# A change to a kernel

A Trainium2 kernel in raw Bass. Each change is traced through the code before it is run; then its result is given, and at the end why.

## The inputs

From the reference program:

~~~python
D_MODEL = 1024
BATCH = 1
SEQ = 2048
DEPTH = 2
DEC_BATCH = 8
DEC_SEQ = 16
PAST_LEN = 256
CHUNK = 64
N_A_LAYERS = DEPTH // 2
N_B_LAYERS = DEPTH - N_A_LAYERS
CONV_WIDTH = 3
D_CONV = D_MODEL
N_HEADS = 16
HEAD_DIM = 64
D_ATTN = N_HEADS * HEAD_DIM
Q_BLOCK = 128
EPS = 1e-6
kernel_name = "yoco_shortconv_stickbreaking_step"
_drawn_inputs = setup_inputs
def setup_inputs(seed: int = 0) -> dict:
    key = jax.random.key(seed)
    ks = jax.random.split(key, 20)
    f32 = jnp.float32
    nrm = lambda k, shape, s: jax.random.normal(k, shape, f32) * s
    return {
        "x_prompt": nrm(ks[0], (BATCH, SEQ, D_MODEL), 1.0),
        "x_sample": nrm(ks[1], (DEC_BATCH, DEC_SEQ, D_MODEL), 1.0),
        "state_conv": nrm(ks[2], (N_A_LAYERS, DEC_BATCH, CONV_WIDTH - 1, D_CONV), 1.0),
        "cache_k": nrm(ks[3], (DEC_BATCH, PAST_LEN, N_HEADS, HEAD_DIM), 1.0),
        "cache_v": nrm(ks[4], (DEC_BATCH, PAST_LEN, N_HEADS, HEAD_DIM), 1.0),
        "a_norm_pre": 1.0 + nrm(ks[5], (N_A_LAYERS, D_MODEL), 0.02),
        "a_w_in": nrm(ks[6], (N_A_LAYERS, D_MODEL, 4 * D_CONV), D_MODEL ** -0.5),
        "a_conv_w": nrm(ks[7], (N_A_LAYERS, CONV_WIDTH, D_CONV), CONV_WIDTH ** -0.5),
        "a_w_out": nrm(ks[8], (N_A_LAYERS, D_CONV, D_MODEL), D_CONV ** -0.5),
        "a_norm_post": 1.0 + nrm(ks[9], (N_A_LAYERS, D_MODEL), 0.02),
        "kv_norm": 1.0 + nrm(ks[10], (D_MODEL,), 0.02),
        "w_k": nrm(ks[11], (D_MODEL, D_ATTN), D_MODEL ** -0.5),
        "w_v": nrm(ks[12], (D_MODEL, D_ATTN), D_MODEL ** -0.5),
        "b_norm_pre": 1.0 + nrm(ks[13], (N_B_LAYERS, D_MODEL), 0.02),
        "b_w_in": nrm(ks[14], (N_B_LAYERS, D_MODEL, 2 * D_ATTN), D_MODEL ** -0.5),
        "b_w_out": nrm(ks[15], (N_B_LAYERS, D_ATTN, D_MODEL), D_ATTN ** -0.5),
        "b_norm_post": 1.0 + nrm(ks[16], (N_B_LAYERS, D_MODEL), 0.02),
    }
def setup_inputs(seed=0):
    import zlib
    import numpy as np
    out = dict(_drawn_inputs(seed))
    spreads = {}
    factors = {'a_norm_post': 3.278, 'kv_norm': 2.886, 'b_norm_pre': 4.149, 'b_norm_post': 4.945}
    for name, (base, spread) in spreads.items():
        noise = np.random.default_rng([zlib.crc32(name.encode()), seed]).standard_normal(out[name].shape)
        drawn = base * np.exp(spread * noise) if base else spread * noise
        out[name] = __import__('jax').numpy.asarray(drawn.astype(out[name].dtype))
    for name, factor in factors.items():
        out[name] = (out[name] * factor).astype(out[name].dtype)
    return out
~~~

## The kernel

This version passes the check below. Parts that the changes do not touch are left out, as marked.

~~~python
import concourse.bass as bass
from concourse import mybir
from contextlib import ExitStack
import numpy as np
F32 = mybir.dt.float32
F32R = mybir.dt.float32r
ALU = mybir.AluOpType
ACT = mybir.ActivationFunctionType
P = 128
D = 1024
KT = D // P
SEQ = 2048
NB, NQ = 8, 16
T = SEQ + NB * NQ
NT = T // P
PAST = 256
H, HD = 16, 64
# ... lines 18 to 23 left out
QT = SEQ // P
QG = 4
# ... lines 26 to 29 left out
def token_tiles(eng, first, second, third=nothing):
# ... lines 31 to 48 left out
def apart(eng, passed):
    eng.sem_inc(passed, 1)
def make_tools(nc, ctx):
    def sb(name, shape, dt=F32):
        return ctx.enter_context(nc.sbuf_tensor(name, shape, dt))
    def pb(name, shape):
        return ctx.enter_context(nc.psum_tensor(name, shape, F32))
    sems = []
    def sem(name):
        sems.append(nc.alloc_semaphore(name))
        return sems[-1]
# ... lines 60 to 63 left out
    def sem2(name, n=2):
        return [sem(f"{name}{i}") for i in range(n)]
# ... lines 66 to 68 left out
        sb, pb, sem, sem2 = make_tools(nc, ctx)
# ... lines 70 to 81 left out
        block = ctx.enter_context(nc.Block())
        @block.sync
        def _(sp):
            def load(j, s):
                sp.wait_ge(xs_ready[s], j)
                if is_sample(j, s):
                    src = x_sample
                else:
                    src = x_prompt[bass.ds((2 * j + s) * P, P), :]
                sp.dma_start(x_in[:, s, :], src).then_inc(x_loaded[s], 16)
            token_tiles(sp, load, nothing)
        @block.scalar
        def _(act):
            act.wait_ge(eps_set, 1)
            def sums(j, s):
                act.wait_ge(x_loaded[s], 16 * (j + 1))
                act.wait_ge(rstd_ready[s], j)
                act.activation(junk[:, :], x_in[:, s, :], ACT.Square,
                               accum_out=ss[:, s:s + 1]).then_inc(squared[s], 1)
                act.wait_ge(squared[s], j + 1)
                act.activation(std[:, s:s + 1], ss[:, s:s + 1], ACT.Sqrt, scale=1.0 / D,
                               bias=epsb[:, :]).then_inc(std_ready[s], 1)
            def high(j, s):
                act.wait_ge(turned[s], j + 1)
                act.activation(xh[:, :, bass.ds((2 * j + s) * P, P)], ps[:, s, :, :],
                               ACT.Copy).then_inc(hi_done[s], 1)
            token_tiles(act, sums, high)
        @block.vector
        def _(dve):
            dve.memset(epsb[:, :], EPS).then_inc(eps_set, 1)
            def scale(j, s):
                dve.wait_ge(std_ready[s], j + 1)
                dve.reciprocal(rstd[:, s:s + 1], std[:, s:s + 1]).then_inc(rstd_ready[s], 1)
                dve.wait_ge(rstd_ready[s], j + 1)
                dve.wait_ge(turned[s], j)
                dve.tensor_scalar(xs[:, s, :], x_in[:, s, :], rstd[:, s:s + 1], None,
                                  ALU.mult).then_inc(xs_ready[s], 1)
            def low(j, s):
                at = bass.ds((2 * j + s) * P, P)
                dve.wait_ge(hi_done[s], j + 1)
                dve.tensor_tensor(xl[:, :, at], ps[:, s, :, :], xh[:, :, at].bitcast(F32),
                                  ALU.subtract).then_inc(lo_done[s], 1)
            token_tiles(dve, scale, low)
        @block.tensor
        def _(pe):
            def turn(j, s):
                pe.wait_ge(xs_ready[s], j + 1)
                pe.wait_ge(lo_done[s], j)
                for kt in range(KT):
                    mm = pe.transpose(ps[:, s, kt, :], xs[:, s, kt * P:(kt + 1) * P], ident[:, :])
                mm.then_inc(turned[s], 1)
            token_tiles(pe, turn, nothing)
# ... lines 134 to 151 left out
    for kt in range(KT):
# ... lines 153 to 155 left out
        mm = pe.matmul(out, w_l[:, kt, :], x_h[:, kt, r], start=False, stop=(kt == KT - 1))
    return mm
def phase_conv(nc, w_in, a_gain, conv_w, state_conv, ident, xh, xl, y_t, conv_p, conv_s):
    with ExitStack() as ctx:
        sb, pb, sem, sem2 = make_tools(nc, ctx)
# ... lines 161 to 180 left out
        consts, st_turned, st_ready, zeroed = sem("c_consts"), sem("c_st_turned"), sem("c_st_ready"), sem("c_zeroed")
# ... lines 182 to 186 left out
        block = ctx.enter_context(nc.Block())
        C, HH, Z, B = range(4)
# ... lines 189 to 192 left out
        def _(sp):
            sp.dma_start(gain[:, :], a_gain.rearrange("(kt p) -> p kt", p=P),
                         allow_slow_non_contiguous=True).then_inc(consts, 16)
            sp.dma_start(st_rows[:, :], state_conv).then_inc(consts, 16)
            for w in range(CW):
                sp.dma_start(cw_all[:, :, w], conv_w[w, :].rearrange("(c p) -> p c", p=P),
                             allow_slow_non_contiguous=True).then_inc(consts, 16)
            with sp.Fori(0, KT) as c:
                sp.wait_ge(evac[B], NG * (c + 2))
                sp.dma_start(y_t[bass.ds(c * P, P), :], sz[:, :]).then_inc(y_stored, 16)
            sp.wait_ge(e_rows, 2)
            sp.dma_start(conv_p, edge_rows[0:2, :]).then_inc(e_stored, 16)
            sp.dma_start(conv_s, edge_rows[2:2 + NB * 2, :]).then_inc(e_stored, 16)
            sp.wait_ge(y_stored, 16 * KT)
            sp.wait_ge(e_stored, 32)
        @block.gpsimd
        def _(pool):
            weight_stream(pool, KT, [(lambda c, b=b: w_v[:, :, b, c, :], gain[:, :]) for b in blocks],
                          (consts, 16 * (2 + CW)), raw, wh, wl, raw_loaded, scaled, hi_ready, w_ready, mm_done, passed)
# ... lines 212 to 298 left out
def phase_out(nc, tag, parts, w_out, post_gain, x_prompt, x_sample, ident, out_prompt, out_sample, x32):
    with ExitStack() as ctx:
        sb, pb, sem, sem2 = make_tools(nc, ctx)
# ... lines 302 to 318 left out
        pt = pb(tag + "pt", [P, 2, KT, P])
# ... lines 320 to 327 left out
        block = ctx.enter_context(nc.Block())
# ... lines 329 to 332 left out
        def _(sp):
# ... lines 334 to 338 left out
            def load(j, s):
# ... lines 340 to 344 left out
                src = x_sample if is_sample(j, s) else x_prompt[bass.ds((2 * j + s) * P, P), :]
# ... lines 346 to 348 left out
        def _(pool):
            def store(j, s):
                pool.wait_ge(summed[s], j + 1)
                apart(pool, passed)
                dst = out_sample if is_sample(j, s) else out_prompt[bass.ds((2 * j + s) * P, P), :]
                pool.dma_start(dst, xn[:, s, :]).then_inc(stored[s], 16)
            token_tiles(pool, nothing, store)
            pool.wait_ge(stored[0], 16 * (NT // 2 + 1))
            pool.wait_ge(stored[1], 16 * (NT // 2))
        @block.scalar
        def _(act):
# ... lines 360 to 362 left out
            def split(j, s):
                if n_in == 1:
                    act.wait_ge(y_loaded[s], 16 * (j + 1))
                else:
                    act.wait_ge(y_whole[s], j + 1)
                act.wait_ge(mm_done[s], j)
                act.activation(yh[s][:, :, :], y_in[:, s, 0, :, :], ACT.Copy).then_inc(y_hi[s], 1)
# ... lines 370 to 389 left out
        def _(dve):
# ... lines 391 to 395 left out
            def split(j, s):
                y = y_in[:, s, 0, :, :]
                if n_in == 3:
                    dve.wait_ge(y_loaded[s], 16 * n_in * (j + 1))
                    dve.tensor_tensor(y, y, y_in[:, s, 1, :, :], ALU.add).then_inc(y_sum[s], 1)
                    dve.wait_ge(y_sum[s], j + 1)
                    dve.tensor_tensor(y, y, y_in[:, s, 2, :, :], ALU.mult).then_inc(y_whole[s], 1)
                dve.wait_ge(y_hi[s], j + 1)
                dve.tensor_tensor(yl[s][:, :, :], y, yh[s][:, :, :].bitcast(F32),
                                  ALU.subtract).then_inc(y_lo[s], 1)
# ... lines 406 to 424 left out
        def _(pe):
            pe.wait_ge(w_lo, KT)
            def multiply(j, s):
                pe.wait_ge(y_lo[s], j + 1)
                pe.wait_ge(normed[s], j)
                for n in range(2):
                    r = slice(n * 512, (n + 1) * 512)
                    for kt in range(KT):
# ... lines 433 to 435 left out
                        mm = pe.matmul(o, yl[s][:, kt, :], wh[:, kt, r], start=False, stop=(kt == KT - 1))
                mm.then_inc(mm_done[s], 1)
            def turn(j, s):
                if x32 is not None:
                    pe.wait_ge(scaled, 2 * j + s + 1)
                    pe.wait_ge(kept[s], j)
                    for kt in range(KT):
                        mm = pe.transpose(pt[:, s, kt, :], xs[:, kt * P:(kt + 1) * P], ident[:, :])
                    mm.then_inc(turned[s], 1)
            token_tiles(pe, multiply, turn)
def phase_qkvz(nc, w_k, w_v, w_qz, kv_gain, b_gain, ident, x32, xl, qh_t, ql_t, kh_t, kl_t, sz_t,
               k_prompt, v_prompt, k_sample, v_sample):
    with ExitStack() as ctx:
        sb, pb, sem, sem2 = make_tools(nc, ctx)
# ... lines 450 to 455 left out
        hi = sb("q_hi", [P, 2, 512], F32R)
        lo = sb("q_lo", [P, 2, 512], F32R)
        full = sb("q_full", [P, 2, 512])
        gate = sb("q_gate", [P, 2, 512])
        rows = sb("q_rows", [P, 2, 4, P])
        pg = [pb(f"q_pg{g}", [P, 512]) for g in range(NG)]
        pt = pb("q_pt", [P, 2, 4, P])
# ... lines 463 to 470 left out
        block = ctx.enter_context(nc.Block())
        K, V, Q, Z = range(4)
# ... lines 473 to 481 left out
        def _(sp):
# ... lines 483 to 485 left out
            def rows_out(c, m, g):
# ... lines 487 to 492 left out
                cols = bass.ds(c * P, P)
# ... lines 494 to 499 left out
            with sp.Fori(0, KT) as c:
                at = bass.ds(c * P, P)
# ... lines 502 to 522 left out
        def _(pool):
            order = [(lambda c: k_v[:, :, c, :], g_kv[:, :]), (lambda c: v_v[:, :, c, :], g_kv[:, :]),
                     (lambda c: qz_v[:, :, 0, c, :], g_b[:, :]), (lambda c: qz_v[:, :, 1, c, :], g_b[:, :])]
            weight_stream(pool, KT, order, (consts, 32), raw, wh, wl, raw_loaded, scaled, hi_ready, w_ready, mm_done, passed)
        @block.tensor
        def _(pe):
            pe.wait_ge(x_lo, NG)
            def turn(c, m, g):
# ... lines 531 to 533 left out
                for i in range(GROUPS[g][1] // P):
                    mm = pe.transpose(pt[:, s, i, :], full[:, s, i * P:(i + 1) * P], ident[:, :])
# ... lines 536 to 543 left out
            with pe.Fori(0, KT) as c:
                for m in range(4):
                    s = m % 2
                    pe.wait_ge(w_ready[s], 2 * c + m // 2 + 1)
                    for g, (a, n) in enumerate(GROUPS):
                        bank_read(c, m, g)
                        mm = project(pe, pg[g][:, 0:n], wh[s], wl[s], xh, xl, a, n)
# ... lines 551 to 562 left out
        def _(act):
# ... lines 564 to 586 left out
        def _(dve):
# ... lines 588 to 605 left out
Z_W = 1024
ORDER = list(reversed(range(NGQ)))
PIECES = [(i, p, min(p + Z_W, (i + 1) * P)) for g in ORDER for i in range(QG * g, QG * (g + 1))
          for p in reversed(range(0, (i + 1) * P, Z_W))]
BLOCKS = [(g, kb) for g in ORDER for kb in range(QG * (g + 1))]
# ... lines 611 to 614 left out
def tile_uses(i):
    last = max(n for n, x in enumerate(PIECES) if x[0] == i)
    return piece_uses(last) + 1
LEAD = 10000
ON_PE, ON_ACT, ON_DVE = -1, 0, 1
def cycle(behind):
# ... lines 621 to 623 left out
    for n in range(N_PIECE):
        turn, k = divmod(n + behind, N_PIECE)
        at = starts[k] + total * turn - LEAD
        items.append((at + total * (at < 0), "score", n, int(at < 0)))
    return [x[1:] for x in sorted(items)]
def phase_attend(nc, qh_t, ql_t, kh_t, kl_t, v_prompt, ident, identr, maskr, oa_t, ob_t):
    with ExitStack() as ctx:
        sb, pb, sem, sem2 = make_tools(nc, ctx)
# ... lines 632 to 634 left out
        v_in = sb("a_v_in", [P, 2, QT, HD])
        v2 = [sb(f"a_v{s}", [P, QT, 2, HD], F32R) for s in range(2)]
        a = [sb(f"a_a{g}", [P, QG, QG * P * (g + 1)]) for g in range(NGQ)]
        keep = sb("a_keep", [P, 2, SEQ])
        prod = sb("a_prod", [P, 2, SEQ + 1])
        ath = [sb(f"a_ath{s}", [P, QG * P], F32R) for s in range(4)]
        atl = [sb(f"a_atl{s}", [P, QG * P], F32R) for s in range(4)]
        o_sb = sb("a_o", [P, 2, QG * P])
        pz = pb("a_pz", [P, 2, Z_W])
        pt = pb("a_pt", [P, 2, QG * P])
        po = pb("a_po", [P, 2, QG * P])
        passed, passed_sp = sem("a_passed"), sem("a_passed_sp")
        qk_loaded, v_loaded = sem2("a_qk_loaded"), sem2("a_v_loaded")
        v_hi, v_ready = sem2("a_v_hi"), sem2("a_v_ready")
        z_ready, z_used = sem2("a_z_ready"), sem2("a_z_used")
        scanned, weighted, one_set = sem2("a_scanned"), sem2("a_weighted"), sem("a_one_set")
        t_ready, at_hi, at_ready, av_done = (sem2("a_t_ready"), sem2("a_at_hi", 4), sem2("a_at_ready", 4),
                                             sem2("a_av_done", 4))
        o_read, o_stored = sem2("a_o_read"), sem2("a_o_stored")
        block = ctx.enter_context(nc.Block())
# ... lines 655 to 660 left out
        def all_heads(eng, behind, score, value=nothing, tail=nothing):
# ... lines 662 to 684 left out
        def _(sp):
            def load(pr, hh):
                rows = bass.ds((2 * pr + hh) * HD, HD)
# ... lines 688 to 690 left out
            def load_v(pr, hh):
                cols = bass.ds((2 * pr + hh) * HD, HD)
                sp.dma_start(v_in[:, hh, :, :], v_prompt[:, cols].rearrange("(b p) d -> p b d", p=P))\
                  .then_inc(v_loaded[hh], 16)
            def pair(pr, last):
                for hh in range(2):
                    for g in ORDER:
                        sp.wait_ge(o_read[g % 2], group_uses(pr, hh, g) + 1)
                        apart(sp, passed_sp)
                        rows, at = bass.ds((2 * pr + hh) * HD, HD), slice(g * QG * P, (g + 1) * QG * P)
                        sp.dma_start(oa_t[rows, at], o_sb[0:HD, g % 2, :]).then_inc(o_stored[g % 2], 16)
                        sp.dma_start(ob_t[rows, at], o_sb[HD:P, g % 2, :]).then_inc(o_stored[g % 2], 16)
                        if g == NGQ - 1 and not last:
                            sp.wait_ge(z_ready[1], per_z * (2 * pr + hh + 1))
# ... lines 705 to 714 left out
            for s in range(2):
                sp.wait_ge(o_stored[s], 32 * H * NGQ // 2)
        @block.tensor
        def _(pe):
            def score(pr, hh, n):
# ... lines 720 to 723 left out
                pe.wait_ge(z_used[s], (2 * pr + hh) * per_z + n // 2)
                for r0 in range(p0, p1, 512):
                    r1 = min(r0 + 512, p1)
                    o = pz[:, s, r0 - p0:r1 - p0]
                    lhs = q2[hh][:, i * P:(i + 1) * P]
# ... lines 729 to 732 left out
                    mm = pe.matmul(o, lhs, kl2[hh][:, r0:r1], start=False, stop=True)
                mm.then_inc(z_ready[s], 1)
            def multiply(pr, hh, b):
                g, kb = BLOCKS[b]
                c0, s = max(0, kb - QG * g) * P, b % 4
                if kb == 0:
                    pe.wait_ge(o_read[g % 2], group_uses(pr, hh, g))
                pe.wait_ge(at_ready[s], (2 * pr + hh) * per_at + b // 4 + 1)
                o = po[:, g % 2, c0:QG * P]
                last = kb == QG * (g + 1) - 1
                pe.matmul(o, v2[hh][:, kb, :, :], ath[s][:, c0:], start=(kb == 0), stop=False,
                          skip_group_check=True)
                pe.matmul(o, v2[hh][:, kb, :, :], atl[s][:, c0:], start=False, stop=last,
                          skip_group_check=True).then_inc(av_done[s], 1)
            def value(pr, hh, b):
                g, kb = BLOCKS[b]
                if b == 0:
                    pe.wait_ge(v_ready[hh], pr + 1)
                if kb == 0:
                    for i in (QG * g + 2, QG * g + 3):
                        pe.wait_ge(weighted[i % 2], (2 * pr + hh) * per_i + tile_uses(i))
                pe.wait_ge(at_ready[(b - 2) % 4], (2 * pr + hh) * per_at + (b - 2) // 4 + 1)
                for i in range(max(kb, QG * g), QG * (g + 1)):
                    q = i - QG * g
                    mm = pe.transpose(pt[:, b % 2, q * P:(q + 1) * P], a[g][:, q, kb * P:(kb + 1) * P],
                                      ident[:, :])
                mm.then_inc(t_ready[b % 2], 1)
# ... lines 760 to 767 left out
            all_heads(pe, ON_PE, score, value, tail)
        @block.scalar
        def _(act):
            def score(pr, hh, n):
                i, p0, p1 = PIECES[n]
                s, g = n % 2, i // QG
                if p1 == (i + 1) * P:
                    if ("score", n, 1) in cycle(ON_ACT) and not (isinstance(pr, int) and pr == 0 and hh == 0):
                        act.wait_ge(av_done[3], (2 * pr + hh - 1) * per_at + group_end[g])
                    act.wait_ge(scanned[i % 2], (2 * pr + hh) * per_i + piece_uses(n))
                act.wait_ge(z_ready[s], (2 * pr + hh) * per_z + n // 2 + 1)
                act.activation(a[g][:, i % QG, p0:p1], pz[:, s, 0:p1 - p0], ACT.Sigmoid, scale=SCALE)
                act.activation(keep[:, i % 2, p0:p1], pz[:, s, 0:p1 - p0], ACT.Sigmoid,
                               scale=-SCALE).then_inc(z_used[s], 1)
            def value(pr, hh, b):
                g, kb = BLOCKS[b]
                c0, s = max(0, kb - QG * g) * P, b % 4
                act.wait_ge(t_ready[b % 2], (2 * pr + hh) * (N_BLOCK // 2) + b // 2 + 1)
                act.wait_ge(av_done[s], (2 * pr + hh) * per_at + b // 4)
                act.activation(ath[s][:, c0:], pt[:, b % 2, c0:], ACT.Copy).then_inc(at_hi[s], 1)
            def tail(pr, hh, g):
                act.wait_ge(av_done[3], (2 * pr + hh) * per_at + group_end[g])
                act.wait_ge(o_stored[g % 2], 32 * (group_uses(pr, hh, g)))
                act.activation(o_sb[:, g % 2, :], po[:, g % 2, :], ACT.Copy).then_inc(o_read[g % 2], 1)
            all_heads(act, ON_ACT, score, value, tail)
        def weight(eng, pr, hh, n):
            i, p0, p1 = PIECES[n]
            s, at = i % 2, SEQ - (i + 1) * P
            piece = a[i // QG][:, i % QG, p0:p1]
            eng.wait_ge(scanned[s], (2 * pr + hh) * per_i + piece_uses(n) + 1)
            eng.tensor_tensor(piece, piece, prod[:, s, at + p0 + 1:at + p1 + 1], ALU.mult).then_inc(weighted[s], 1)
        @block.vector
        def _(dve):
            def score(pr, hh, n):
                i, p0, p1 = PIECES[n]
                s, at = i % 2, SEQ - (i + 1) * P
                dve.wait_ge(z_used[n % 2], (2 * pr + hh) * per_z + n // 2 + 1)
                if p1 == (i + 1) * P:
                    dve.wait_ge(weighted[s], (2 * pr + hh) * per_i + piece_uses(n))
                    start = 1.0
                else:
                    dve.wait_ge(scanned[s], (2 * pr + hh) * per_i + piece_uses(n))
                    start = prod[:, s, at + p1:at + p1 + 1]
                back = keep[:, s, p0:p1][:, ::-1]
                dve.tensor_tensor_scan(prod[:, s, at + p0:at + p1][:, ::-1], back, back, start,
                                       ALU.mult, ALU.bypass).then_inc(scanned[s], 1)
                if i % QG not in POOL_TILES:
                    weight(dve, pr, hh, n)
            def value(pr, hh, b):
                g, kb = BLOCKS[b]
                c0, s = max(0, kb - QG * g) * P, b % 4
                dve.wait_ge(at_hi[s], (2 * pr + hh) * per_at + b // 4 + 1)
                dve.tensor_tensor(atl[s][:, c0:], pt[:, b % 2, c0:], ath[s][:, c0:].bitcast(F32),
                                  ALU.subtract).then_inc(at_ready[s], 1)
            dve.memset(prod[:, :, SEQ:SEQ + 1], 1.0).then_inc(one_set, 1)
            dve.wait_ge(one_set, 1)
            all_heads(dve, ON_DVE, score, value)
        @block.gpsimd
        def _(pool):
            def score(pr, hh, n):
                if PIECES[n][0] % QG in POOL_TILES:
                    weight(pool, pr, hh, n)
            def split_v(pr, hh):
                pool.wait_ge(v_loaded[hh], 16 * (pr + 1))
                apart(pool, passed)
                pool.tensor_copy(v2[hh][:, :, 0, :], v_in[:, hh, :, :]).then_inc(v_hi[hh], 1)
                pool.wait_ge(v_hi[hh], pr + 1)
                pool.tensor_tensor(v2[hh][:, :, 1, :], v_in[:, hh, :, :], v2[hh][:, :, 0, :].bitcast(F32),
                                   ALU.subtract).then_inc(v_ready[hh], 1)
            def value(pr, hh, b):
                if b == N_BLOCK // 2:
                    if hh == 0:
                        pool.wait_ge(av_done[3], (2 * pr) * per_at)
                        split_v(pr, 1)
                    elif not (isinstance(pr, int) and pr == NPAIR - 1):
                        pool.wait_ge(av_done[3], (2 * pr + 1) * per_at)
                        split_v(pr + 1, 0)
# ... lines 845 to 1028 stand in the diff
    flat = lambda ap: ap.rearrange("b t d -> (b t) d")
    heads = lambda ap: ap.rearrange("b t h d -> (b t) (h d)")
    xp, xsm, yp, ysm = flat(x_prompt), flat(x_sample), flat(y_prompt), flat(y_sample)
    kp, vp, ks, vs = heads(k_prompt), heads(v_prompt), heads(k_sample), heads(v_sample)
    def scratch(name, shape):
        return nc.dram_tensor(name, shape, F32, kind="Internal").ap()
    y_t, qh_t, ql_t, kh_t, kl_t, sz_t, oa_t, ob_t = (
        scratch(n, [D, T]) for n in ("y_t", "qh_t", "ql_t", "kh_t", "kl_t", "sz_t", "oa_t", "ob_t"))
    x1 = scratch("x1", [T, D])
    with ExitStack() as ctx:
        sb, pb, sem, sem2 = make_tools(nc, ctx)
        ident = sb("ident", [P, P])
        mask = sb("mask", [P, P])
        mask_s = sb("mask_s", [P, NQ])
        identr = sb("identr", [P, P], F32R)
        maskr = sb("maskr", [P, P], F32R)
        mask_sr = sb("mask_sr", [P, NQ], F32R)
        loaded, rounded = sem("k_loaded"), sem("k_rounded")
        with nc.Block() as block:
            @block.sync
            def _(sp):
                for dst, src in ((ident, ident_in), (mask, mask_in), (mask_s, mask_s_in)):
                    sp.dma_start(dst[:, :], src).then_inc(loaded, 16)
            @block.vector
            def _(dve):
                dve.wait_ge(loaded, 48)
                for dst, src in ((identr, ident), (maskr, mask), (mask_sr, mask_s)):
                    dve.tensor_copy(dst[:, :], src[:, :]).then_inc(rounded, 1)
                dve.wait_ge(rounded, 3)
        with ExitStack() as act_ctx:
            slab_at = (nc.sbuf_base + 31) // 32 * 32
            act_ctx.enter_context(nc.sbuf_tensor("slab", [P, KT * T], F32))
            at_slab = lambda name, dt: nc.alloc_sbuf_tensor_at(name, [P, KT, T], dt, offset=slab_at)
            with nc.sbuf_tensor("a_xh", [P, KT, T], F32R) as xh:
                xl = at_slab("a_xl", F32R)
                phase_norm_in(nc, xp, xsm, ident, xh, xl)
                phase_conv(nc, a_w_in[0], a_norm_pre[0], a_conv_w[0], state_conv[0].rearrange("b w d -> (b w) d"),
                           ident, xh, xl, y_t, conv_p[0, 0], conv_s[0].rearrange("b w d -> (b w) d"))
            x32 = at_slab("b_x32", F32)
            phase_out(nc, "f_", [y_t], a_w_out[0], a_norm_post[0], xp, xsm, ident,
                      x1[0:SEQ, :], x1[SEQ:T, :], x32)
            phase_qkvz(nc, w_k, w_v, b_w_in[0], kv_norm, b_norm_pre[0], ident, x32, at_slab("b_xl", F32R),
                       qh_t, ql_t, kh_t, kl_t, sz_t, kp, vp, ks, vs)
        phase_attend(nc, qh_t, ql_t, kh_t, kl_t, vp, ident, identr, maskr, oa_t, ob_t)
        phase_attend_sample(nc, qh_t, ql_t, kh_t, kl_t, cache_k.rearrange("b t h d -> b t (h d)"),
                            cache_v.rearrange("b t h d -> b t (h d)"), vs, ident, identr, mask_sr, oa_t, ob_t)
        phase_out(nc, "g_", [oa_t, ob_t, sz_t], b_w_out[0], b_norm_post[0], x1[0:SEQ, :], x1[SEQ:T, :], ident,
                  yp, ysm, None)
_INS = ["x_prompt", "x_sample", "state_conv", "cache_k", "cache_v", "a_norm_pre", "a_w_in", "a_conv_w",
        "a_w_out", "a_norm_post", "kv_norm", "w_k", "w_v", "b_norm_pre", "b_w_in", "b_w_out", "b_norm_post"]
_OUTS = [(1, SEQ, D), (NB, NQ, D), (1, 1, 2, D), (1, NB, 2, D), (1, SEQ, H, HD), (1, SEQ, H, HD),
         (NB, NQ, H, HD), (NB, NQ, H, HD)]
def kernel(**inputs):
    import concourse.bacc as bacc
    from concourse.bass_utils import run_bass_kernel_spmd
    nc = bacc.Bacc("TRN2", target_bir_lowering=False, num_devices=1)
    arrays = {name: np.ascontiguousarray(inputs[name]) for name in _INS}
    arrays["ident"] = np.eye(P, dtype=np.float32)
    arrays["mask"] = np.where(np.arange(P)[None, :] >= np.arange(P)[:, None], MASKED, 0.0).astype(np.float32)
    arrays["mask_s"] = np.where(np.arange(NQ)[None, :] >= np.arange(P)[:, None] % NQ, MASKED, 0.0)\
# ... lines 1089 to 1094 left out
~~~

## The check

Each version is built for the chip and then run in the instruction-level simulator with its race detector on. The run must end, and the outputs must be finite and agree with the reference within bounds. A version can fail by a data race, a semaphore race, a deadlock, NaN or inf, wrong values, a read of memory that it has not written, or a refusal by the build. The simulator fills memory that was never written with NaN and refuses most reads of bytes that still belong to an earlier tile. The race detector takes semaphore waits and drains, with what follows from them, as order. Queue order serves between TensorE's matmuls and transposes, except in the row-tile case below; on another engine it does not order a compute instruction's write after an earlier compute instruction's read, whatever the distance. It also counts as data races, when nothing orders them, two engines on one PSUM bank and 32-partition quadrant, reads included; two matmuls from different row tiles of one tiling mode into one bank and quadrant; and two Pool instructions in which different Q7 cores both read or both write the same 16 partitions, the cores being counted from each operand's start partition. A wait on an engine's compute instruction covers its earlier compute instructions. Most reads of SBUF or PSUM bytes last written under another tensor's name are refused, padding included.

## Change 1, to the kernel above

~~~diff
--- before.py
+++ after.py
@@ -845,184 +845,278 @@
             split_v(0, 0)
             pool.wait_ge(one_set, 1)
             all_heads(pool, ON_DVE, score, value)
+def stream_order(eng, keys, values, score, weigh, finish):
+    def steps(j, s, last, more):
+        score(j, s)
+        if last is not None:
+            finish(*last)
+        if more is not None:
+            keys(*more)
+        weigh(j, s)
+        if more is not None:
+            values(*more)
+    keys(0, 0)
+    values(0, 0)
+    steps(0, 0, None, (0, 1))
+    with eng.Fori(0, NB // 2 - 1) as j:
+        steps(j, 1, (j, 0), (j + 1, 0))
+        steps(j + 1, 0, (j, 1), (j + 1, 1))
+    steps(NB // 2 - 1, 1, (NB // 2 - 1, 0), None)
+    finish(NB // 2 - 1, 1)
+def wait_past(eng, sem, count):
+    if not (isinstance(count, int) and count <= 0):
+        eng.wait_ge(sem, count)
 def phase_attend_sample(nc, qh_t, ql_t, kh_t, kl_t, cache_k, cache_v, v_sample, ident, identr, mask_r,
                         oa_t, ob_t):
     with ExitStack() as ctx:
         sb, pb, sem, sem2 = make_tools(nc, ctx)
-        NK, HH, KB = PAST + NQ, H // 2, PAST // P
-        q_all = sb("s_q", [P, H, P])
-        knh = sb("s_knh", [P, H, P], F32R)
-        knl = sb("s_knl", [P, H, P], F32R)
-        q_pad = [sb(f"s_q_pad{s}", [P, HH * (P + NQ)], F32R) for s in range(2)]
-        k_in = sb("s_k_in", [P, KB, H, 2, HD])
-        v_in = sb("s_v_in", [P, KB, D])
-        vn_in = sb("s_vn_in", [NQ, D])
-        kth = sb("s_kth", [P, H, PAST], F32R)
-        ktl = sb("s_ktl", [P, H, PAST], F32R)
-        v2 = sb("s_v2", [P, KB, H, 2, HD], F32R)
-        vn2 = sb("s_vn2", [NQ, H, 2, HD], F32R)
+        NK, KB = PAST + NQ, PAST // P
+        HP = KT // 2
+        W = HP * P
+        PAD = P + 2 * NQ
+        qh, ql, knh, knl = (sb(f"s_{n}", [P, KT, P]) for n in ("qh", "ql", "knh", "knl"))
+        pad_h = [sb(f"s_pad_h{s}", [P, 2, HP * PAD], F32R) for s in range(2)]
+        pad_l = [sb(f"s_pad_l{s}", [P, 2, HP * PAD], F32R) for s in range(2)]
+        k_in = [sb(f"s_k_in{s}", [P, KB, D]) for s in range(2)]
+        v_in = [sb(f"s_v_in{s}", [P, KB, D]) for s in range(2)]
+        vn_in = [sb(f"s_vn_in{s}", [NQ, D]) for s in range(2)]
+        kth = [sb(f"s_kth{s}", [P, KT, NK], F32R) for s in range(2)]
+        ktl = [sb(f"s_ktl{s}", [P, KT, NK], F32R) for s in range(2)]
+        vh = [sb(f"s_vh{s}", [P, KB, D], F32R) for s in range(2)]
+        vl = [sb(f"s_vl{s}", [P, KB, D], F32R) for s in range(2)]
+        vnh = [sb(f"s_vnh{s}", [NQ, D], F32R) for s in range(2)]
+        vnl = [sb(f"s_vnl{s}", [NQ, D], F32R) for s in range(2)]
         a = sb("s_a", [P, 2, NK])
         keep = sb("s_keep", [P, 2, NK])
         prod = sb("s_prod", [P, 2, NK + 1])
-        ath = [sb(f"s_ath{s}", [P, KB + 1, P], F32R) for s in range(2)]
-        atl = [sb(f"s_atl{s}", [P, KB + 1, P], F32R) for s in range(2)]
-        o_sb = sb("s_o", [P, H, P])
+        ath = [sb(f"s_ath{f}", [P, KB + 1, P], F32R) for f in range(2)]
+        atl = [sb(f"s_atl{f}", [P, KB + 1, P], F32R) for f in range(2)]
+        own = sb("s_own", [P, 2, P])
+        o_t = sb("s_o_t", [P, KT, P])
+        none = sb("s_none", [P, KT, P])
         pz = pb("s_pz", [P, 2, 512])
-        pt = pb("s_pt", [P, 2, 4, P])
-        po = pb("s_po", [P, H, P])
-        loaded, k_loaded, v_loaded = sem("s_loaded"), sem("s_k_loaded"), sem("s_v_loaded")
-        zeroed, q_set = sem("s_zeroed"), sem2("s_q_set")
+        pk = pb("s_pk", [P, 2, 4, P])
+        pa = pb("s_pa", [P, 2, 4, P])
+        po = pb("s_po", [P, 2, W])
+        loaded, cleared = sem("s_loaded"), sem("s_cleared")
+        k_loaded, v_loaded = sem2("s_k_loaded"), sem2("s_v_loaded")
+        small, ahead = sem("s_small"), sem("s_ahead")
         k_turned, k_hi, k_lo = sem2("s_k_turned"), sem2("s_k_hi"), sem2("s_k_lo")
         v_hi, v_lo = sem("s_v_hi"), sem("s_v_lo")
+        vn_hi, vn_lo = sem("s_vn_hi"), sem("s_vn_lo")
         z_ready, z_used, scanned, weighted = sem2("s_z_ready"), sem2("s_z_used"), sem2("s_scanned"), sem2("s_weighted")
         a_turned, at_hi, at_lo, av_done = sem2("s_a_turned"), sem2("s_at_hi"), sem2("s_at_lo"), sem2("s_av_done")
-        o_read, o_stored = sem("s_o_read"), sem("s_o_stored")
+        picked, o_turned, o_read = sem2("s_picked"), sem2("s_o_turned"), sem2("s_o_read")
+        o_stored = sem("s_o_stored")
         block = ctx.enter_context(nc.Block())
-        NROUND = KB * H // 4
+        NROUND = KB * KT // 4
+        RS = NROUND // 2
         new = slice(SEQ, T)
-        head_major = lambda ap: ap[:, new].rearrange("(h d) t -> d h t", d=HD)
+        feature_major = lambda ap: ap[:, new].rearrange("(kt p) t -> p kt t", p=P)
         @block.sync
         def _(sp):
-            for dst, top, bottom in ((q_all, qh_t, ql_t), (knh, kh_t, kh_t), (knl, kl_t, kl_t)):
-                for part, src in ((slice(0, HD), top), (slice(HD, P), bottom)):
-                    d = dst[part, :, :] if dst is q_all else dst[part, :, :].bitcast(F32)
-                    sp.dma_start(d, head_major(src)).then_inc(loaded, 16)
-            with sp.Fori(0, NB) as b:
-                sp.wait_ge(k_turned[1], NROUND // 2 * b)
-                for twin in range(2):
-                    for kb in range(KB):
-                        sp.dma_start(k_in[:, kb, :, twin, :],
-                                     cache_k[b, kb * P:(kb + 1) * P, :].rearrange("p (h d) -> p h d", d=HD))\
-                          .then_inc(k_loaded, 16)
-                sp.wait_ge(v_lo, 2 * b)
-                sp.dma_start(v_in[:, :, :], cache_v[b, :, :].rearrange("(kb p) n -> p kb n", p=P))\
-                  .then_inc(v_loaded, 16)
-                sp.dma_start(vn_in[:, :], v_sample[bass.ds(b * NQ, NQ), :]).then_inc(v_loaded, 16)
-            sp.wait_ge(o_read, 4)
-            for part, dst in ((slice(0, HD), oa_t), (slice(HD, P), ob_t)):
-                sp.dma_start(head_major(dst), o_sb[part, :, :]).then_inc(o_stored, 16)
+            def fetch(j, s):
+                b = 2 * j + s
+                for r in range(2):
+                    wait_past(sp, k_turned[r], RS * (b - 1))
+                for kb in range(KB):
+                    sp.dma_start(k_in[s][:, kb, :], cache_k[b, kb * P:(kb + 1) * P, :]).then_inc(k_loaded[s], 16)
+                wait_past(sp, v_lo, b - 1)
+                wait_past(sp, vn_lo, b - 1)
+                for kb in range(KB):
+                    sp.dma_start(v_in[s][:, kb, :], cache_v[b, kb * P:(kb + 1) * P, :]).then_inc(v_loaded[s], 16)
+                sp.dma_start(vn_in[s][:, :], v_sample[bass.ds(b * NQ, NQ), :]).then_inc(v_loaded[s], 16)
+            for dst, src in ((qh, qh_t), (ql, ql_t), (knh, kh_t), (knl, kl_t)):
+                sp.dma_start(dst[:, :, :], feature_major(src)).then_inc(loaded, 16)
+            fetch(0, 0)
+            fetch(0, 1)
+            with sp.Fori(1, NB // 2) as j:
+                fetch(j, 0)
+                fetch(j, 1)
+            sp.wait_ge(cleared, 6)
+            sp.dma_start(feature_major(ob_t), none[:, :, :]).then_inc(o_stored, 16)
+            for f in range(2):
+                sp.wait_ge(o_read[f], 2 * NB)
+            sp.dma_start(feature_major(oa_t), o_t[:, :, :]).then_inc(o_stored, 16)
             sp.wait_ge(o_stored, 32)
+        @block.gpsimd
+        def _(pool):
+            def keys(j, s):
+                b = 2 * j + s
+                at = bass.ds(b * NQ, NQ)
+                wait_past(pool, z_ready[1], b - 1)
+                wait_past(pool, vn_lo, b)
+                apart(pool, ahead)
+                for top in range(2):
+                    rows = slice(top * HD, (top + 1) * HD)
+                    for pad, q in ((pad_h[s], qh), (pad_l[s], ql)):
+                        pool.tensor_copy(pad[rows, :, :].rearrange("p f (i r) -> p f i r", r=PAD)
+                                         [:, :, :, top * NQ:(top + 1) * NQ],
+                                         q[rows, :, at].rearrange("p (f i) t -> p f i t", f=2))\
+                            .then_inc(small, 1)
+                    pool.wait_ge(small, 6 * b + 2 * (top + 1))
+                    apart(pool, ahead)
+                for dst, src in ((kth[s], knh), (ktl[s], knl)):
+                    pool.tensor_copy(dst[:, :, PAST:NK], src[:, :, at]).then_inc(small, 1)
+            def values(j, s):
+                b = 2 * j + s
+                pool.wait_ge(v_loaded[s], 16 * (KB + 1) * (j + 1))
+                wait_past(pool, av_done[1], b - 1)
+                pool.wait_ge(small, 6 * (b + 1))
+                apart(pool, ahead)
+                pool.tensor_copy(vnh[s][:, :], vn_in[s][:, :]).then_inc(vn_hi, 1)
+                pool.wait_ge(vn_hi, b + 1)
+                pool.tensor_tensor(vnl[s][:, :], vn_in[s][:, :], vnh[s][:, :].bitcast(F32), ALU.subtract)\
+                    .then_inc(vn_lo, 1)
+            for s in range(2):
+                for pad in (pad_h[s], pad_l[s]):
+                    pool.memset(pad[:, :, :].bitcast(F32), 0.0).then_inc(cleared, 1)
+            pool.memset(none[:, :, :], 0.0).then_inc(cleared, 1)
+            pool.memset(prod[:, :, NK:NK + 1], 1.0).then_inc(cleared, 1)
+            pool.wait_ge(cleared, 6)
+            pool.wait_ge(loaded, 64)
+            stream_order(pool, keys, values, nothing, nothing, nothing)
         @block.tensor
         def _(pe):
-            pe.wait_ge(loaded, 96)
-            with pe.Fori(0, NB) as b:
-                pe.wait_ge(k_loaded, 32 * KB * (b + 1))
+            def keys(j, s):
+                b = 2 * j + s
+                pe.wait_ge(k_loaded[s], 16 * KB * (j + 1))
                 for r in range(NROUND):
-                    s, kb = r % 2, r // (H // 4)
-                    pe.wait_ge(k_lo[s], NROUND // 2 * b + r // 2)
-                    if r < 2:
-                        pe.wait_ge(at_lo[s], 2 * b)
+                    slot, kb, i0 = r % 2, r // 2, 4 * (r % 2)
+                    wait_past(pe, k_lo[slot], RS * b + r // 2)
                     for i in range(4):
-                        h = (4 * r + i) % H
-                        mm = pe.transpose(pt[:, s, i, :], k_in[:, kb, h, :, :], ident[:, :])
-                    mm.then_inc(k_turned[s], 1)
+                        at = slice((i0 + i) * P, (i0 + i + 1) * P)
+                        mm = pe.transpose(pk[:, slot, i, :], k_in[s][:, kb, at], ident[:, :])
+                    mm.then_inc(k_turned[slot], 1)
+            def score(j, s):
+                b = 2 * j + s
+                pe.wait_ge(small, 6 * (b + 1))
+                for r in range(2):
+                    pe.wait_ge(k_lo[r], RS * (b + 1))
                 for f in range(2):
-                    pe.wait_ge(q_set[f], b + 1)
-                    pe.wait_ge(z_used[f], b)
-                    for s in range(2):
-                        pe.wait_ge(k_lo[s], NROUND // 2 * (b + 1))
-                    lhs = [q_pad[f][:, j * P:(j + 1) * P] for j in range(HH)]
-                    for j in range(HH):
-                        o = pz[:, f, 0:PAST]
-                        pe.matmul(o, lhs[j], kth[:, HH * f + j, :], start=(j == 0), stop=False)
-                        pe.matmul(o, lhs[j], ktl[:, HH * f + j, :], start=False, stop=(j == HH - 1))
-                    for j in range(HH):
-                        o = pz[:, f, PAST:NK]
-                        at = bass.ds(b * NQ, NQ)
-                        pe.matmul(o, lhs[j], knh[:, HH * f + j, at], start=(j == 0), stop=False)
-                        pe.matmul(o, lhs[j], knl[:, HH * f + j, at], start=False, stop=False)
-                    pe.matmul(o, identr[:, :], mask_r[:, :], start=False, stop=True).then_inc(z_ready[f], 1)
+                    wait_past(pe, z_used[f], b)
+                    for i in range(HP):
+                        hi, lo = (pad[s][:, f, i * P:(i + 1) * P] for pad in (pad_h, pad_l))
+                        kh, kl = (kt[s][:, HP * f + i, :] for kt in (kth, ktl))
+                        o = pz[:, f, 0:NK]
+                        pe.matmul(o, hi, kh, start=(i == 0), stop=False)
+                        pe.matmul(o, hi, kl, start=False, stop=False)
+                        pe.matmul(o, lo, kh, start=False, stop=False)
+                    pe.matmul(pz[:, f, PAST:NK], identr[:, :], mask_r[:, :], start=False, stop=True)\
+                        .then_inc(z_ready[f], 1)
+            def weigh(j, s):
+                b = 2 * j + s
                 for f in range(2):
                     pe.wait_ge(weighted[f], b + 1)
+                    wait_past(pe, o_read[f], 2 * b)
                     for kb in range(KB):
-                        pe.transpose(pt[:, f, kb, :], a[:, f, kb * P:(kb + 1) * P], ident[:, :])
-                    pe.transpose(pt[0:NQ, f, KB, :], a[:, f, PAST:NK], ident[:, :]).then_inc(a_turned[f], 1)
-                pe.wait_ge(v_lo, 2 * (b + 1))
+                        pe.transpose(pa[:, f, kb, :], a[:, f, kb * P:(kb + 1) * P], ident[:, :])
+                    pe.transpose(pa[0:NQ, f, KB, :], a[:, f, PAST:NK], ident[:, :]).then_inc(a_turned[f], 1)
+                pe.wait_ge(v_lo, b + 1)
+                pe.wait_ge(vn_lo, b + 1)
                 for f in range(2):
                     pe.wait_ge(at_lo[f], 2 * (b + 1))
-                    for j in range(HH):
-                        h = HH * f + j
-                        o = po[:, h, bass.ds(b * NQ, NQ)]
-                        c = slice(j * NQ, (j + 1) * NQ)
-                        for kb in range(KB):
-                            pe.matmul(o, v2[:, kb, h, :, :], ath[f][:, kb, c], start=(kb == 0), stop=False)
-                            pe.matmul(o, v2[:, kb, h, :, :], atl[f][:, kb, c], start=False, stop=False)
-                        pe.matmul(o, vn2[:, h, :, :], ath[f][0:NQ, KB, c], start=False, stop=False)
-                        mm = pe.matmul(o, vn2[:, h, :, :], atl[f][0:NQ, KB, c], start=False, stop=True)
+                    wait_past(pe, picked[f], HP * b)
+                    cols = slice(f * W, (f + 1) * W)
+                    for kb in range(KB + 1):
+                        rows = slice(0, P if kb < KB else NQ)
+                        hi, lo = (at[f][rows, kb, :] for at in (ath, atl))
+                        val_h = vh[s][:, kb, cols] if kb < KB else vnh[s][:, cols]
+                        val_l = vl[s][:, kb, cols] if kb < KB else vnl[s][:, cols]
+                        pe.matmul(po[:, f, :], hi, val_h, start=(kb == 0), stop=False)
+                        pe.matmul(po[:, f, :], hi, val_l, start=False, stop=False)
+                        mm = pe.matmul(po[:, f, :], lo, val_h, start=False, stop=(kb == KB))
                     mm.then_inc(av_done[f], 1)
+            def finish(j, s):
+                b = 2 * j + s
+                for f in range(2):
+                    pe.wait_ge(picked[f], HP * (b + 1))
+                    pe.transpose(pa[:, f, 0, :], own[:, f, :], ident[:, :]).then_inc(o_turned[f], 1)
+            stream_order(pe, keys, nothing, score, weigh, finish)
         @block.scalar
         def _(act):
-            with act.Fori(0, NB) as b:
+            def keys(j, s):
+                b = 2 * j + s
+                wait_past(act, z_ready[1], b - 1)
                 for r in range(NROUND):
-                    s, kb, h0 = r % 2, r // (H // 4), (4 * r) % H
-                    act.wait_ge(k_turned[s], NROUND // 2 * b + r // 2 + 1)
-                    if r == 0:
-                        act.wait_ge(z_ready[1], b)
-                    act.activation(kth[:, h0:h0 + 4, kb * P:(kb + 1) * P], pt[:, s, :, :],
-                                   ACT.Copy).then_inc(k_hi[s], 1)
-                act.wait_ge(v_loaded, 32 * (b + 1))
-                act.wait_ge(av_done[1], b)
-                split = lambda ap: ap.rearrange("p kb (h d) -> p (kb h) d", d=HD)
-                act.activation(v2[:, :, :, 0, :].rearrange("p kb h d -> p (kb h) d"), split(v_in[:, :, :]),
-                               ACT.Copy).then_inc(v_hi, 1)
-                act.activation(vn2[:, :, 0, :], vn_in[:, :].rearrange("p (h d) -> p h d", d=HD),
-                               ACT.Copy).then_inc(v_hi, 1)
+                    slot, kb, i0 = r % 2, r // 2, 4 * (r % 2)
+                    act.wait_ge(k_turned[slot], RS * b + r // 2 + 1)
+                    act.activation(kth[s][:, i0:i0 + 4, kb * P:(kb + 1) * P], pk[:, slot, :, :],
+                                   ACT.Copy).then_inc(k_hi[slot], 1)
+            def values(j, s):
+                b = 2 * j + s
+                act.wait_ge(v_loaded[s], 16 * (KB + 1) * (j + 1))
+                wait_past(act, av_done[1], b - 1)
+                act.activation(vh[s][:, :, :], v_in[s][:, :, :], ACT.Copy).then_inc(v_hi, 1)
+            def score(j, s):
+                b = 2 * j + s
                 for f in range(2):
                     act.wait_ge(z_ready[f], b + 1)
-                    act.wait_ge(a_turned[f], b)
+                    wait_past(act, a_turned[f], b)
                     act.activation(a[:, f, :], pz[:, f, 0:NK], ACT.Sigmoid, scale=SCALE)
-                    act.wait_ge(scanned[f], b)
+                    wait_past(act, scanned[f], b)
                     act.activation(keep[:, f, :], pz[:, f, 0:NK], ACT.Sigmoid, scale=-SCALE)\
                        .then_inc(z_used[f], 1)
+            def weigh(j, s):
+                b = 2 * j + s
                 for f in range(2):
                     act.wait_ge(a_turned[f], b + 1)
-                    act.wait_ge(av_done[f], b)
-                    act.activation(ath[f][:, 0:KB, :], pt[:, f, 0:KB, :], ACT.Copy).then_inc(at_hi[f], 1)
-                    act.activation(ath[f][0:NQ, KB, :], pt[0:NQ, f, KB, :], ACT.Copy).then_inc(at_hi[f], 1)
-            act.wait_ge(av_done[1], NB)
-            for n in range(4):
-                act.activation(o_sb[:, 4 * n:4 * n + 4, :], po[:, 4 * n:4 * n + 4, :], ACT.Copy)\
-                   .then_inc(o_read, 1)
+                    wait_past(act, av_done[f], b)
+                    act.activation(ath[f][:, 0:KB, :], pa[:, f, 0:KB, :], ACT.Copy).then_inc(at_hi[f], 1)
+                    act.activation(ath[f][0:NQ, KB, :], pa[0:NQ, f, KB, :], ACT.Copy).then_inc(at_hi[f], 1)
+            def finish(j, s):
+                b = 2 * j + s
+                for f in range(2):
+                    act.wait_ge(o_turned[f], b + 1)
+                    for top in range(2):
+                        rows = slice(top * HD, (top + 1) * HD)
+                        mine = pa[rows, f, 0, :].rearrange("p (i g q) -> p i g q", g=2, q=NQ)[:, :, top, :]
+                        act.activation(o_t[rows, HP * f:HP * (f + 1), bass.ds(b * NQ, NQ)], mine,
+                                       ACT.Copy).then_inc(o_read[f], 1)
+            stream_order(act, keys, values, score, weigh, finish)
         @block.vector
         def _(dve):
-            for f in range(2):
-                dve.memset(q_pad[f][:, :].bitcast(F32), 0.0).then_inc(zeroed, 1)
-                dve.memset(prod[:, f, NK:NK + 1], 1.0).then_inc(zeroed, 1)
-            dve.wait_ge(zeroed, 4)
-            dve.wait_ge(loaded, 96)
-            with dve.Fori(0, NB) as b:
-                for f in range(2):
-                    dve.wait_ge(z_ready[f], b)
-                    dve.tensor_copy(q_pad[f][:, :].rearrange("p (j r) -> p j r", r=P + NQ)[:, :, 0:NQ],
-                                    q_all[:, HH * f:HH * (f + 1), bass.ds(b * NQ, NQ)]).then_inc(q_set[f], 1)
+            def keys(j, s):
+                b = 2 * j + s
                 for r in range(NROUND):
-                    s, kb, h0 = r % 2, r // (H // 4), (4 * r) % H
+                    slot, kb, i0 = r % 2, r // 2, 4 * (r % 2)
                     at = slice(kb * P, (kb + 1) * P)
-                    dve.wait_ge(k_hi[s], NROUND // 2 * b + r // 2 + 1)
-                    dve.tensor_tensor(ktl[:, h0:h0 + 4, at], pt[:, s, :, :],
-                                      kth[:, h0:h0 + 4, at].bitcast(F32), ALU.subtract).then_inc(k_lo[s], 1)
-                dve.wait_ge(v_hi, 2 * (b + 1))
-                split = lambda ap: ap.rearrange("p kb (h d) -> p (kb h) d", d=HD)
-                part = lambda i: v2[:, :, :, i, :].rearrange("p kb h d -> p (kb h) d")
-                dve.tensor_tensor(part(1), split(v_in[:, :, :]), part(0).bitcast(F32), ALU.subtract)\
-                   .then_inc(v_lo, 1)
-                dve.tensor_tensor(vn2[:, :, 1, :], vn_in[:, :].rearrange("p (h d) -> p h d", d=HD),
-                                  vn2[:, :, 0, :].bitcast(F32), ALU.subtract).then_inc(v_lo, 1)
+                    dve.wait_ge(k_hi[slot], RS * b + r // 2 + 1)
+                    dve.tensor_tensor(ktl[s][:, i0:i0 + 4, at], pk[:, slot, :, :],
+                                      kth[s][:, i0:i0 + 4, at].bitcast(F32), ALU.subtract)\
+                       .then_inc(k_lo[slot], 1)
+            def values(j, s):
+                b = 2 * j + s
+                dve.wait_ge(v_hi, b + 1)
+                dve.tensor_tensor(vl[s][:, :, :], v_in[s][:, :, :], vh[s][:, :, :].bitcast(F32),
+                                  ALU.subtract).then_inc(v_lo, 1)
+            def score(j, s):
+                b = 2 * j + s
                 for f in range(2):
                     dve.wait_ge(z_used[f], b + 1)
-                    dve.wait_ge(weighted[f], b)
+                    wait_past(dve, weighted[f], b)
                     dve.tensor_tensor_scan(prod[:, f, 0:NK][:, ::-1], keep[:, f, :][:, ::-1],
                                            keep[:, f, :][:, ::-1], 1.0, ALU.mult, ALU.bypass)\
                        .then_inc(scanned[f], 1)
                     dve.wait_ge(scanned[f], b + 1)
                     dve.tensor_tensor(a[:, f, :], a[:, f, :], prod[:, f, 1:NK + 1], ALU.mult)\
                        .then_inc(weighted[f], 1)
+            def weigh(j, s):
+                b = 2 * j + s
                 for f in range(2):
                     dve.wait_ge(at_hi[f], 2 * (b + 1))
-                    dve.tensor_tensor(atl[f][:, 0:KB, :], pt[:, f, 0:KB, :], ath[f][:, 0:KB, :].bitcast(F32),
+                    dve.tensor_tensor(atl[f][:, 0:KB, :], pa[:, f, 0:KB, :], ath[f][:, 0:KB, :].bitcast(F32),
                                       ALU.subtract).then_inc(at_lo[f], 1)
-                    dve.tensor_tensor(atl[f][0:NQ, KB, :], pt[0:NQ, f, KB, :],
+                    dve.tensor_tensor(atl[f][0:NQ, KB, :], pa[0:NQ, f, KB, :],
                                       ath[f][0:NQ, KB, :].bitcast(F32), ALU.subtract).then_inc(at_lo[f], 1)
+                for f in range(2):
+                    dve.wait_ge(av_done[f], b + 1)
+                    wait_past(dve, o_turned[f], b)
+                    for i in range(HP):
+                        rows = slice(2 * NQ * i, 2 * NQ * (i + 1))
+                        dve.tensor_copy(own[rows, f, :], po[rows, f, i * P:(i + 1) * P]).then_inc(picked[f], 1)
+            dve.wait_ge(cleared, 6)
+            stream_order(dve, keys, values, score, weigh, nothing)
 def build(nc, x_prompt, x_sample, state_conv, cache_k, cache_v, a_norm_pre, a_w_in, a_conv_w, a_w_out,
           a_norm_post, kv_norm, w_k, w_v, b_norm_pre, b_w_in, b_w_out, b_norm_post, ident_in, mask_in,
           mask_s_in, y_prompt, y_sample, conv_p, conv_s, k_prompt, v_prompt, k_sample, v_sample):
~~~

### Trace

1. The diff, in order.
- New `stream_order`, `wait_past`: issue order of stages, and waits dropped for integer counts at or below 0.
- `phase_attend_sample` buffers: feature-major `qh, ql, knh, knl`; double `pad_h/pad_l`, `k_in`, `v_in`, `vn_in`, `kth/ktl`, `vh/vl`, `vnh/vnl`; new `own`, `o_t`, `none`.
- PSUM: `pz`, `pk`, `pa`, `po`, two banks each.
- Semaphores: new `cleared`, `small`, `ahead`, `vn_hi/vn_lo`, `picked`, `o_turned`; several now in pairs.
- SP, PE, ACT, DVE bodies rewritten; Pool now fills pads and new-token keys and splits new values.

2. Does it fit? Bytes per partition: q/k 16384; pads 4·2·640·4 = 20480; `k_in` 16384; `v_in` 16384; `vn_in` 8192; `kth`+`ktl` 4·8·272·4 = 34816; `vh`+`vl` 32768; `vnh`+`vnl` 16384; a/keep/prod 6536; ath/atl 6144; own 1024; `o_t`+`none` 8192. The sum is 183688, plus 2176 of constants, 185864 against about 212992. PSUM is 8 banks of 8, no two tensors sharing one. The phase allocates 39 semaphores.

3. Loop coverage. Prologue handles b=0; `Fori(0, 3)` runs steps b=1,2 then 3,4 then 5,6; the tail runs b=7, finishing 6 then 7. Each step is score(b), finish(b-1), keys(b+1), weigh(b), values(b+1). Every batch appears once per stage.

4. DMA reuse. `NROUND`=4, `RS`=2. For b=2, `wait_past(sp, k_turned[r], RS * (b - 1))` asks 2 of both slots, i.e. batch 0's four rounds, whose reader of `k_in[0]` is PE only. `v_lo`≥1 and `vn_lo`≥1 cover DVE, ACT (through `v_hi`) and Pool reads. Can a later DMA help fill `k_loaded[s]` early? Batch 2's DMAs start only after `k_turned`, which follows PE's passed wait for 32; `v_loaded` at 48 per trip is gated likewise by both readers. No count is shared in flight between batches.

5. Layout of padded queries. The write lands at i·160 + 16·top; lhs block i starts at 128·i, so the column is 32i+16·top+q; i=3 ends at 512 exactly, inside 640. Rows 0–63 carry the even head, 64–127 the odd. Output row 32i+16·top+q is head 2(4f+i)+top. `mask_r` depends on p%16 = q, which matches. Cells never written by copies are zeroed once by `memset`, and the same cells are overwritten each batch, so zeros survive.

6. Pool and its cores. For top=1, the operands start at partition 64, so core 0 serves 64–79, unlike full-width instructions where core 4 does. Are these ordered? `cleared`≥6 precedes batch 0; `small`≥6b+2 stands before top=1, 6b+4 before the full `kth/ktl` copies, 6(b+1) before `values`; `vn_hi` separates the subtraction, and `vn_lo`≥b precedes the next keys. Since an instruction's order on Pool is not a barrier between cores, as the Trainium skill's GPSIMD Engine Reference states, these waits are needed, and all are present.
Pad and new-key overwrites: batch 2 waits `z_ready[1]`≥1, the last score matmul of batch 0. Pool touches no PSUM.

7. Keys. PE round r waits `k_lo[slot]` ≥ 2b + r//2, all earlier uses of that `pk` bank. ACT reads, then DVE after `k_hi`, so two readers never share a bank at once. `kth[0]` in batch 2: ACT waits `z_ready[1]`≥1, and PE had waited `k_lo`, so DVE's earlier read of `kth` is covered too. `ktl` follows through `k_hi`.

8. Score. PE needs `small`≥6(b+1) and `k_lo`≥2(b+1), so all 272 columns of both splits are written. `z_used[f]`≥b frees `pz`. ACT writes `a` after `a_turned`≥b, and `keep` after `scanned`≥b; DVE writes `prod` after `weighted`≥b, and reads column NK, set by Pool under `cleared`.
The first matmul has `start=(i == 0)` over 0:NK; the rest accumulate, and the mask adds on 256:272. Columns 0:256 never see `stop=True`. Does this corrupt anything? The Trainium skill's PSUM page says setting `last_mm` has no observable effect, and the next batch's `start` clears the bank. Whether a group check objects to stopping a narrower slice is not visible; `skip_group_check=True` appears for narrowing slices in `phase_attend`. This remains a residual risk.

9. Values and weights. `vh[0]` in batch 2 waits `av_done[1]`≥1; PE had waited `v_lo`, covering DVE's read. `vnh/vnl` wait likewise on Pool. In `pa`, weigh(b) writes after `o_read[f]`≥2b, i.e. both ACT reads in finish(b-1). ACT's two copies give `at_hi` 2(b+1), then DVE reads. finish(b) writes `pa[:, f, 0, :]` after `picked[f]`≥4(b+1), which comes behind DVE's `pa` reads and so behind ACT's.
The `po` matmul is [128 rows × 512] in one bank, K=128 then K=16 from partition 0; only rows 0:16 of block KB are read, and these are written. One start, one closing stop over the same slice. `picked[f]`≥4b protects `po` from the next batch.

10. Output selection. DVE copies po[32i:32i+32, tile i] into `own`, full 128 rows in four copies at legal starts 0/32/64/96. `o_turned`≥b guards overwriting. The transpose gives [feature, (i,g,q)], and `mine` picks g=top for feature rows of that half, placing head 2(4f+i)+top at tile 4f+i, partition 64·top+d. `feature_major` agrees. `ob_t` gets zeros, so the later sum oa+ob is right. Dropping low×low changes only a second-order term.

11. Could the queues block? Batch 0: ACT and DVE finish keys(0), values(0) without needing PE beyond keys(0). PE score(0) needs Pool keys(0), which need only loads. PE weigh(0) needs `v_lo`≥1, `vn_lo`≥1, both earlier on their queues. Step 1: DVE reaches score(1) after picking batch 0, PE score(1) needs `z_used`≥1 and `small`≥12, Pool keys(1) need `vn_lo`≥1 only; PE finish(0) needs `picked`≥4; ACT finish(0) follows. Pool values(2) need `av_done[1]`≥1, behind nothing later. SP fetch(2) needs `v_lo`≥1. Step 7 repeats this without new keys; SP ends on `o_read`≥16, matching 2·8. No cycle.

12. Weighing. No race, count error or layout error survived. The riskiest new access is PE's finish transpose reusing `pa[:, f, 0, :]` while ACT and DVE still use that bank, closed by `pe.wait_ge(picked[f], HP * (b + 1))` and, on the other side, `wait_past(pe, o_read[f], 2 * b)`. The narrow stop of the mask matmul is the remaining doubt. The forecast is a pass.

Verdict before the run: it passes the check (chance of passing: 77 in 100).

### Result

The version passed the check.

## Why change 1 passed

A near version failed with a data race:

~~~text
RaceCondition: Serialization hazard (Pool instruction with Q7 core 0 reading SBUF partitions 64-79 then Pool instruction with Q7 core 4 reading SBUF partitions 64-79): the earlier instruction is Pool instruction #615 and engine Pool is only synchronized with Pool instructions through #611 when the current instruction issues; two Q7 cores both reading, or both writing, the same 16 SBUF partitions at the same time can corrupt data and hang the Pool engine (seen on trn2 hardware). Make the Pool engine wait for the earlier instruction's completion before it issues the current one.
Earlier instruction:
[cut]
~~~

From that version to this one:

~~~diff
--- before.py
+++ after.py
@@ -946,4 +946,5 @@
                 at = bass.ds(b * NQ, NQ)
                 wait_past(pool, z_ready[1], b - 1)
+                wait_past(pool, vn_lo, b)
                 apart(pool, ahead)
                 for top in range(2):
@@ -954,4 +955,6 @@
                                          q[rows, :, at].rearrange("p (f i) t -> p f i t", f=2))\
                             .then_inc(small, 1)
+                    pool.wait_ge(small, 6 * b + 2 * (top + 1))
+                    apart(pool, ahead)
                 for dst, src in ((kth[s], knh), (ktl[s], knl)):
                     pool.tensor_copy(dst[:, :, PAST:NK], src[:, :, at]).then_inc(small, 1)
@@ -960,4 +963,5 @@
                 pool.wait_ge(v_loaded[s], 16 * (KB + 1) * (j + 1))
                 wait_past(pool, av_done[1], b - 1)
+                pool.wait_ge(small, 6 * (b + 1))
                 apart(pool, ahead)
                 pool.tensor_copy(vnh[s][:, :], vn_in[s][:, :]).then_inc(vn_hi, 1)
~~~

The easiest place to break is Pool's `keys`. For `top=1` the copies read `q[rows, :, at]` and write the pads from partition 64, so core 0 serves partitions 64–79. The copies just behind, `pool.tensor_copy(dst[:, :, PAST:NK], src[:, :, at])`, start at partition 0, so core 4 serves 64–79. Queue order does not keep the cores apart: the GPSIMD page says consecutive Pool instructions are no barrier between cores, and the check and the message make two cores reading the same 16 partitions a race.

`pool.wait_ge(small, 6 * b + 2 * (top + 1))` keeps this right. At `top=1` it asks for 6b+4, so both lower-half copies have finished before a full-height copy issues. At `top=0` it asks for 6b+2, which also covers the previous batch's full-height copies before core 0 returns to partition 64.

The near version lacks that line. Its message shows core 0, then core 4, reading 64–79, with Pool synchronized only through #611 while the earlier instruction is #615. The earlier one is likely a `top=1` copy and the later one likely a `knh` or `knl` copy. The message names the hazard as real on trn2; this version on a chip is not run.

The trace in hindsight. The forecast was right, and step 6 decided it: it named core 0 against core 4 on 64–79 and quoted the closing wait at 6b+4.

Step 2 is false: "39 semaphores". The phase allocates 41.

Step 6 overstates with "these waits are needed": the `vn_hi` wait is not needed against the core hazard, since both instructions touch only partitions 0–15 from start 0, on core 0. It is there for the subtraction's read of `vnh`. The wait at 6b+2 is not needed against the core hazard either: the `top=0` copies keep to partitions 0–63, and `values` of the previous batch has already waited for that batch's full-height copies at 6b.

Step 11 is false: "Pool keys(1) need `vn_lo`≥1 only". They also wait for `small` at 8 and 10, met by Pool's own copies. Its "Pool keys(0), which need only loads" is false in the same way: Pool also waits for `cleared` at 6 and `small` at 2 and 4, met by its own memsets and copies.

The pass settles step 8's doubt: the narrow `stop=True` on `PAST:NK` is accepted. No step rested on left-out lines.

To carry over. When work moves to Pool and operands starting at partition 64 mix with full-height ones, check that a semaphore wait or an explicit drain separates any two instructions in which different cores both read or both write the same 16 partitions.
